# A change to a kernel

A Trainium2 kernel in Tile for eight cores. Each change is traced through the code before it is run; then its result is given, and at the end why.

## The inputs

From the reference program:

~~~python
D_MODEL = 1024
BATCH = 1
SEQ = 256
DEPTH = 1
MOBA_HEADS = 8
MOBA_HEAD_DIM = 64
MOBA_WIDTH = MOBA_HEADS * MOBA_HEAD_DIM
MOBA_BLOCK = 256
MOBA_TOPK = 3
MOBA_QCHUNK = 16
HGRN_HEADS = 4
HGRN_EXPAND = 128
HGRN_HEAD_DIM = 128
HGRN_WIDTH = HGRN_HEADS * HGRN_EXPAND
HGRN_CHUNK = 64
IN_SIZES = (MOBA_WIDTH, MOBA_WIDTH, MOBA_WIDTH,
            HGRN_WIDTH, HGRN_WIDTH, HGRN_WIDTH, HGRN_WIDTH,
            D_MODEL, D_MODEL)
IN_COLS = sum(IN_SIZES)
PEER_HEADS = 8
PEER_NKEYS = 128
PEER_EXPERTS = PEER_NKEYS * PEER_NKEYS
PEER_KEY_DIM = 128
PEER_HALF = PEER_KEY_DIM // 2
PEER_TOPK = 16
PEER_TOKEN_CHUNK = 512
DEEPNORM_ALPHA = (2.0 * DEPTH) ** 0.25
DEEPNORM_BETA = (8.0 * DEPTH) ** -0.25
LN_EPS = 1e-5
RMS_EPS = 1e-6
kernel_name = "hybrid_moba_hgrn2_peer_deepnorm_adaln"
F32 = jnp.float32
_drawn_inputs = setup_float32
def setup_float32(seed: int = 0) -> dict:
    key = jax.random.key(0)
    ks = jax.random.split(key, 20)
    D, L = D_MODEL, DEPTH
    n = jax.random.normal
    return {
        'x': n(ks[0], (BATCH, SEQ, D), F32),
        'c': n(ks[1], (BATCH, D), F32),
        'w_ada': n(ks[2], (L, D, 6 * D), F32) * (0.5 * D ** -0.5),
        'b_ada': n(ks[3], (L, 6 * D), F32) * 0.01,
        'w_in': n(ks[4], (L, D, IN_COLS), F32) * D ** -0.5,
        'w_branch_a': n(ks[5], (L, MOBA_WIDTH, D), F32) * (MOBA_WIDTH ** -0.5 * DEEPNORM_BETA),
        'w_branch_b': n(ks[6], (L, HGRN_WIDTH, D), F32) * (HGRN_WIDTH ** -0.5 * DEEPNORM_BETA),
        'w_out': n(ks[7], (L, D, D), F32) * (D ** -0.5 * DEEPNORM_BETA),
        'hgrn_lb': 1.0 + 0.1 * n(ks[8], (L + 1, HGRN_WIDTH), F32),
        'hgrn_norm_g': 1.0 + 0.01 * n(ks[9], (L, HGRN_WIDTH), F32),
        'ln1_g': 1.0 + 0.01 * n(ks[10], (L, D), F32),
        'ln1_b': 0.01 * n(ks[11], (L, D), F32),
        'peer_wq': n(ks[12], (L, D, PEER_HEADS * PEER_KEY_DIM), F32) * D ** -0.5,
        'peer_subkeys': n(ks[13], (L, PEER_HEADS, 2, PEER_NKEYS, PEER_HALF), F32) * PEER_HALF ** -0.5,
        'peer_u': n(ks[14], (L, PEER_EXPERTS, D), F32) * D ** -0.5,
        'peer_v': n(ks[15], (L, PEER_EXPERTS, D), F32) * DEEPNORM_BETA,
        'ln2_g': 1.0 + 0.01 * n(ks[16], (L, D), F32),
        'ln2_b': 0.01 * n(ks[17], (L, D), F32),
    }
def setup_float32(seed=0):
    import zlib
    import numpy as np
    out = dict(_drawn_inputs(seed))
    spreads = {}
    factors = {'b_ada': 5.304,
     'hgrn_lb': 23.841,
     'hgrn_norm_g': 200.0,
     'ln1_g': 66.909,
     'ln1_b': 66.349,
     'ln2_g': 194.414,
     'ln2_b': 188.271,
     'w_branch_a': 2.78}
    for name, (base, spread) in spreads.items():
        noise = np.random.default_rng([zlib.crc32(name.encode()), seed]).standard_normal(out[name].shape)
        drawn = base * np.exp(spread * noise) if base else spread * noise
        out[name] = __import__('jax').numpy.asarray(drawn.astype(out[name].dtype))
    for name, factor in factors.items():
        out[name] = (out[name] * factor).astype(out[name].dtype)
    return out
def setup_inputs():
    return {k: jnp.asarray(v).astype(jnp.bfloat16) for k, v in setup_float32(0).items()}
~~~

## The kernel

This version passes the check below. Lines that stand in the diff are not repeated here, as marked.

~~~python
import numpy as np
import ml_dtypes
import concourse.bass as bass
import concourse.tile as tile
from concourse import mybir
from concourse.kernels.custom_comms.mesh import (
    tile_mesh_allgather_device,
    tile_mesh_alltoall_device,
    tile_mesh_reducescatter_device,
)
ACT = mybir.ActivationFunctionType
OP = mybir.AluOpType
AX = mybir.AxisListType
BF = mybir.dt.bfloat16
F32 = mybir.dt.float32
# ... lines 16 to 21 stand in the diff
NC_ = sum(SEGLEN)
def input_shard_spec():
    return {
        "c": (None, ALL),
        "w_ada": (None, ALL, None),
        "w_branch_a": (None, None, ALL),
        "w_branch_b": (None, None, ALL),
        "w_out": (None, None, ALL),
        "hgrn_lb": (None, ("core_a", "core_b")),
        "hgrn_norm_g": (None, ALL),
        "peer_u": (None, ALL, None),
        "peer_v": (None, ALL, None),
    }
def _consts():
    c = np.zeros((128, 3, 128), np.float32)
    c[:, 0] = np.eye(128)
    c[:, 1] = np.arange(128)[None, :]
# ... lines 39 to 49 stand in the diff
        sl = 2.0 ** -(h + 1)
        for off, qt, nk in ((0, 0, 128), (128, 1, 256)):
            dist = (q + 128 * qt) - np.arange(nk)[None, :]
            bias[h, :, off:off + nk] = np.where(dist >= 0, -sl * dist, -1e30)
    bf = ml_dtypes.bfloat16
    return (np.concatenate([c.reshape(128, -1), d.reshape(128, -1)], 1).astype(bf),
            bias.reshape(1024, 384).astype(bf))
def kernel(tc, ins, outs):
    nc = tc.nc
    V, S, P, T = nc.vector, nc.scalar, nc.gpsimd, nc.tensor
    cst_np, bias_np = _consts()
# ... lines 61 to 67 stand in the diff
            tc.psum_pool(name="pa", bufs=4) as pa:
        def st(name, shape, dt=F32, tag=None):
            return sb.tile(shape, dt, name=name, tag=tag or name)
        def tr():
            return pt.tile([128, 1024], BF, name="trp", tag="tr")
        def mm():
# ... lines 74 to 138 stand in the diff
            n = j1 - j0
            ps = mm()
# ... lines 141 to 190 stand in the diff
        b = st("b", [128, 256])
        V.tensor_tensor_scan(b[:], rst[:], lf[:], 0.0, OP.mult, OP.add)
        b3 = b[:].rearrange("p (n t) -> p n t", n=4)
        dr = st("dr", [128, 4, 64])
        V.tensor_tensor(dr[:], b3, b3[:, :, 32:33].to_broadcast([128, 4, 64]), OP.subtract)
        drf = dr[:].rearrange("p n t -> p (n t)")
        dl = st("dl", [128, 4, 64])
        V.tensor_tensor(dl[:], b3[:, :, 63:64].to_broadcast([128, 4, 64]), b3, OP.subtract)
        e1 = st("e1", [128, 256])
        e2 = st("e2", [128, 256])
        e3 = st("e3", [128, 256])
        e4 = st("e4", [128, 256])
        S.activation(e1[:], drf, ACT.Exp)
        S.activation(e2[:], drf, ACT.Exp, scale=-1.0)
        S.activation(e3[:], b[:], ACT.Exp)
        S.activation(e4[:], dl[:].rearrange("p n t -> p (n t)"), ACT.Exp)
        qs_ = st("qs_", [128, 256])
        sig(qs_[:], p_q[:, 0:256])
        V.tensor_tensor(qs_[:], p_q[:, 0:256], qs_[:], OP.mult)
        qd = st("qd", [128, 256], BF)
        kd = st("kd", [128, 256], BF)
        qi = st("qi", [128, 256], BF)
        kl = st("kl", [128, 256], BF)
        V.tensor_tensor(qd[:], qs_[:], e1[:], OP.mult)
        V.tensor_tensor(kd[:], kk[:], e2[:], OP.mult)
        V.tensor_tensor(qi[:], qs_[:], e3[:], OP.mult)
        V.tensor_tensor(kl[:], kk[:], e4[:], OP.mult)
        p_n = acc()
        ivn = st("ivn", [128, 2, 192], BF)
        for a in range(2):
            for k in range(8):
                T.matmul(p_n[:, 256 * a:256 * a + 128], hT[:, k, 128 * a:128 * a + 128], win[:, k, 0:128], start=(k == 0), stop=(k == 7))
            for k in range(8):
                T.matmul(p_n[:, 256 * a + 128:256 * a + 192], hT[:, k, 128 * a:128 * a + 128], win[:, k, 384:448], start=(k == 0), stop=(k == 7))
        V.tensor_copy(ivn[:], p_n[:].rearrange("p (a n) -> p a n", a=2)[:, :, 0:192])
        p_gq = acc()
        projT(p_gq[:, 0:256], 192, 128)
# ... lines 228 to 234 stand in the diff
        V.tensor_tensor(gs[:], p_gq[0:64, 0:256], gs[:], OP.mult)
        V.tensor_scalar(gs[:], gs[:], prmT[0:64, 82:83], None, OP.mult)
        tkl = tr()
        for a in range(2):
            T.transpose(tkl[:, 128 * a:128 * a + 128], kl[:, 128 * a:128 * a + 128], ident)
        kln = st("kln", [128, 256], BF)
        V.tensor_copy(kln[:], tkl[:, 0:256])
# ... lines 242 to 258 stand in the diff
            T.matmul(p_a[:, 0:128], kd[:, 128 * a:128 * a + 128], qd[:, 128 * a:128 * a + 128], start=True, stop=True)
            am = wk.tile([128, 128], BF, name="am")
            V.scalar_tensor_tensor(am[:], p_a[:, 0:128], 3e38, hmask, OP.min, OP.mult)
            T.matmul(p_o[:, 128 * a:128 * a + 128], ivn[:, a, 0:128], am[:], start=True, stop=False)
            for n in (2 * a, 2 * a + 1):
                if n:
                    T.matmul(p_o[:, 64 * n:64 * n + 64], Sb[:, n - 1, :], qi[:, 64 * n:64 * n + 64], start=False, stop=(n % 2 == 1))
        osq = st("osq", [128, 256], BF)
        S.activation(osq[:], p_o[:, 0:256], ACT.Square)
        ones = st("ones", [128, 128], BF)
        V.memset(ones[:], 1.0)
        p_s = mm()
        T.matmul(p_s[:, 0:256], ones[:], osq[:], start=True, stop=True)
        eps_r = st("eps_r", [128, 1])
        V.memset(eps_r[:], 1e-6)
        eps_l = st("eps_l", [128, 1])
        V.memset(eps_l[:], 1e-5)
        rs = st("rs", [64, 256])
        S.activation(rs[:], p_s[0:64, 0:256], ACT.Ln, bias=eps_r[0:64], scale=1.0 / 128)
        S.activation(rs[:], rs[:], ACT.Exp, scale=-0.5)
# ... lines 279 to 298 stand in the diff
        pT = st("pT", [128, 384], BF)
        V.tensor_copy(pT[:], tp[:, 0:384])
        p_y = acc()
        T.matmul(p_y[64:128, 0:128], ivn[:, 0, 128:192], pT[:, 0:128], start=True, stop=True)
        T.matmul(p_y[64:128, 128:256], ivn[:, 0, 128:192], pT[:, 128:256], start=True, stop=False)
        T.matmul(p_y[64:128, 128:256], ivn[:, 1, 128:192], pT[:, 256:384], start=False, stop=True)
        V.tensor_copy(yab[64:128, :], p_y[64:128, 0:256])
        sga = st("sga", [128, 256])
        sgb = st("sgb", [128, 256])
        p_ga = acc()
        projT(p_ga[:, 0:256], 704, 128)
        sig(sga[:], p_ga[:, 0:256])
        p_gb = acc()
        projT(p_gb[:, 0:256], 832, 128)
        sig(sgb[:], p_gb[:, 0:256])
        yall = st("yall", [128, 8, 256], BF)
        tile_mesh_allgather_device(tc, yall[:], yab[:], "R p f -> S p R f", replica_groups=G)
        p_b = acc()
        p_a2 = acc()
        for s in range(8):
            T.matmul(p_b[:, 0:256], wab[0:64, s, :], yall[0:64, s, :], start=(s == 0), stop=(s == 7))
            T.matmul(p_a2[:, 0:256], wab[64:128, s, :], yall[64:128, s, :], start=(s == 0), stop=(s == 7))
        V.tensor_tensor(sga[:], sga[:], p_a2[:, 0:256], OP.mult)
        V.tensor_tensor(sgb[:], sgb[:], p_b[:, 0:256], OP.mult)
        mix = st("mix", [128, 256], BF)
        V.tensor_tensor(mix[:], sga[:], sgb[:], OP.add)
        mall = st("mall", [128, 8, 256], BF, "xn")
        tile_mesh_allgather_device(tc, mall[:], mix[:], "R p f -> S p R f", replica_groups=G)
# ... lines 327 to 335 stand in the diff
        gm = st("gm", [128, 8])
        bm = st("bm", [128, 8])
        V.tensor_scalar(adaT[:, 32:40], adaT[:, 32:40], 1.0, None, OP.add)
        V.tensor_tensor(gm[:], prmT[:, 48:56], adaT[:, 32:40], OP.mult)
        V.tensor_tensor(bm[:], prmT[:, 56:64], adaT[:, 32:40], OP.mult)
        V.tensor_tensor(bm[:], bm[:], adaT[:, 24:32], OP.add)
        xoT = st("xoT", [128, 8, 32])
        xtp = tr()
        for k in range(8):
            T.transpose(xtp[:, 32 * k:32 * k + 32], xo[:, 128 * k:128 * k + 128], ident[0:32, 0:32])
        V.tensor_scalar(xoT[:].rearrange("p k t -> p (k t)"), xtp[:, 0:256], ALPHA, None, OP.mult)
        onef = st("onef", [128, 128])
# ... lines 348 to 406 stand in the diff
            T.transpose(t_[:, 128 * h:128 * h + 128], sk[:, h, :], ident)
        V.tensor_copy(skT[:].rearrange("p h n -> p (h n)"), t_[:])
        p_q2 = acc()
        for h in range(8):
# ... lines 411 to 417 stand in the diff
        V.tensor_tensor(qhl[:, 1], qf[:], qhl[:, 0], OP.subtract)
        s12 = st("s12", [128, 2, 2, 128])
        for p in range(2):
            ps = mm()
            for h in range(8):
                for a in range(2):
                    T.matmul(ps[32 * (h % 4):32 * (h % 4) + 32, 128 * (h // 4):128 * (h // 4) + 128],
                             qhl[64 * p:64 * p + 64, a, h, :], skT[64 * p:64 * p + 64, h, :],
                             start=(a == 0), stop=(a == 1), tile_position=(64 * p, 32 * (h % 4)))
            S.activation(s12[:, p].rearrange("p g n -> p (g n)"), ps[:, 0:256], ACT.Copy)
        v16 = st("v16", [128, 2, 2, 16])
        i16 = st("i16", [128, 2, 2, 16], U32)
        def top16(val, idx, src, n):
            V.max(val[:, 0:8], src)
            V.max_index(idx[:, 0:8], val[:, 0:8], src)
            tmp = wk.tile([128, n], F32, name="mr%d" % n)
            V.match_replace(tmp[:], val[:, 0:8], src, -3e38)
            V.max(val[:, 8:16], tmp[:])
            V.max_index(idx[:, 8:16], val[:, 8:16], tmp[:])
        for p in range(2):
            for g in range(2):
# ... lines 439 to 444 stand in the diff
            for g in range(2):
                V.tensor_tensor(o[:, g].rearrange("p (a b) -> p a b", b=ln),
                                v16[:, 0, g, a0:a0 + cnt].unsqueeze(2).to_broadcast([128, cnt, ln]),
                                v16[:, 1, g, 0:ln].unsqueeze(1).to_broadcast([128, cnt, ln]), OP.add)
        best = st("best", [128, 2, 16])
        pos = st("pos", [128, 2, 16], U32)
        for g in range(2):
            top16(best[:, g], pos[:, g], cand[:, g], NC_)
# ... lines 453 to 537 stand in the diff
~~~

## The check

Each version is built for the chip and then run in the instruction-level simulator with its race detector on. The run must end, and the outputs must be finite and agree with the reference within bounds. A version can fail by a data race, a semaphore race, a deadlock, NaN or inf, wrong values, a read of memory that it has not written, or a refusal by the build. The simulator fills memory that was never written with NaN and refuses most reads of bytes that still belong to an earlier tile. Tile gives a tile its slot at its first write; tiles of one tag take their slots in the order in which the code first writes them, while other ready work may be reordered; a deadlock over slots is found when the kernel is built.

## Change 1, to the kernel above

~~~diff
--- before.py
+++ after.py
@@ -16,6 +16,7 @@
 U32 = mybir.dt.uint32
 G = [list(range(8))]
 ALPHA = 2.0 ** 0.25
+SYNC = mybir.DependencyInfo(mybir.DependencyClass.Sync, mybir.DependencyReason.DATA)
 ALL = ("core_a", "core_b", "hbm")
 SEGLEN = [16, 8, 5, 4, 3, 2, 2, 2] + [1] * 8
 START = [int(v) for v in np.concatenate([[0], np.cumsum(SEGLEN)[:-1]])]
@@ -39,11 +40,10 @@
     s = np.arange(128)[:, None]
     t = np.arange(128)[None, :]
     c[:, 2] = ((s // 64) == (t // 64)) & (s <= t)
-    d = np.zeros((128, 3, 16, 16), np.float32)
-    d[:, 0] = np.asarray(START)[None, None, :]
-    ln = np.asarray([0] + SEGLEN[:-1])
-    d[:, 1] = ln[None, None, :]
-    d[:, 2] = np.arange(16)[None, None, :]
+    d = np.zeros((128, 3, 16), np.float32)
+    d[:, 0] = np.asarray(START)[None]
+    d[:, 1] = np.asarray([0] + SEGLEN[:-1])[None]
+    d[:, 2] = np.arange(16)[None]
     bias = np.zeros((8, 128, 384), np.float32)
     q = np.arange(128)[:, None]
     for h in range(8):
@@ -61,7 +61,7 @@
     cst_d = nc.inline_tensor(cst_np, name="cst_np")
     bias_d = nc.inline_tensor(bias_np, name="bias_np")
     with tc.sbuf_pool(name="sb", bufs=1) as sb, \
-            tc.sbuf_pool(name="us", bufs=3) as us, \
+            tc.sbuf_pool(name="us", bufs=6) as us, \
             tc.sbuf_pool(name="wk", bufs=2) as wk, \
             tc.psum_pool(name="pt", bufs=2) as pt, \
             tc.psum_pool(name="pm", bufs=2) as pm, \
@@ -74,65 +74,55 @@
             return pm.tile([128, 512], F32, name="mmp", tag="mm")
         def acc():
             return pa.tile([128, 512], F32, name="accp", tag="acc")
-        pid = nc.sync.partition_id()
+        S.preload_act_table_set("natural_log_exp_and_others")
         cT = st("cT", [128, 1], BF)
         S.dma_start(out=cT[:], in_=ins["c"][0:1, :].rearrange("a p -> p a"))
         wada = st("wada", [128, 6144], BF, "big12")
         nc.sync.dma_start(out=wada[:, 0:2048], in_=ins["w_ada"][0, :, 0:2048])
         xn = st("xn", [128, 2, 1024], BF)
         S.dma_start(out=xn[:], in_=ins["x"][0].rearrange("(a p) d -> p a d", p=128))
-        cst = st("cst", [128, 384 + 768], BF)
+        cst = st("cst", [128, 432], BF)
         S.dma_start(out=cst[:], in_=cst_d[:, :])
+        pid = nc.sync.partition_id()
         ident = cst[:, 0:128]
         iota = cst[:, 128:256]
         hmask = cst[:, 256:384]
-        k3 = cst[:, 384:1152].rearrange("p (n k a) -> p n k a", n=3, k=16)
+        k3c = cst[:, 384:432].rearrange("p (n a) -> p n a", n=3)
         prm = st("prm", [128, 128], BF)
         V.memset(prm[:], 0.0)
+        bulk = []
+        def dep(later, earlier):
+            tc.add_manual_dep(later.ins, earlier.ins.name, SYNC, reason="load order")
+        def bload(out, in_, depth=3):
+            i = nc.sync.dma_start(out=out, in_=in_)
+            if len(bulk) >= depth:
+                dep(i, bulk[-depth])
+            bulk.append(i)
+            return i
         win = st("win", [128, 8, 960], BF, "big15")
         wsrc = ins["w_in"][0]
         def wload(col, off, n):
-            nc.sync.dma_start(out=win[:, :, col:col + n],
-                              in_=wsrc[:, bass.ds(off, n)].rearrange("(k p) n -> p k n", p=128))
+            bload(win[:, :, col:col + n], wsrc[:, bass.ds(off, n)].rearrange("(k p) n -> p k n", p=128))
         p64 = pid * 64
         p128 = pid * 128
         ph = (pid // 2) * 128
         po = (pid // 2) * 256 + 64 - p64
         wload(576, 2048 + ph, 128)
         wload(448, 1536 + ph, 128)
-        wload(0, 2560 + p64, 64)
-        wload(64, 2560 + po, 64)
-        wload(384, 1024 + p64, 64)
-        wload(256, p64, 64)
-        wload(320, 512 + p64, 64)
-        wload(192, 3072 + p64, 64)
-        wload(704, 3584 + p128, 128)
-        wload(832, 4608 + p128, 128)
-        bias = st("bias", [128, 384], BF)
-        nc.sync.dma_start(out=bias[:], in_=bias_d[bass.ds(p128, 128), :])
         for nm, r0, n in (("b_ada", 0, 48), ("ln1_g", 48, 8), ("ln1_b", 56, 8), ("ln2_g", 64, 8), ("ln2_b", 72, 8)):
             P.dma_start(out=prm[r0:r0 + n, :], in_=ins[nm][0].rearrange("(r p) -> r p", p=128))
         P.dma_start(out=prm[80:82, :], in_=ins["hgrn_lb"][:, :])
         P.dma_start(out=prm[82:83, 0:64], in_=ins["hgrn_norm_g"][:, :])
-        nc.sync.dma_start(out=wada[:, 2048:6144], in_=ins["w_ada"][0, :, 2048:6144])
-        xo = st("xo", [32, 1024], BF)
-        nc.sync.dma_start(out=xo[:], in_=ins["x"][0, bass.ds(pid * 32, 32), :])
-        wab = st("wab", [128, 8, 128], BF)
-        nc.sync.dma_start(out=wab[0:64], in_=ins["w_branch_b"][0].rearrange("(s p) n -> p s n", p=64))
-        nc.sync.dma_start(out=wab[64:128], in_=ins["w_branch_a"][0].rearrange("(s p) n -> p s n", p=64))
-        wout = st("wout", [128, 8, 128], BF)
-        nc.sync.dma_start(out=wout[:], in_=ins["w_out"][0].rearrange("(k p) n -> p k n", p=128))
-        sk = st("sk", [128, 8, 128], BF)
-        nc.sync.dma_start(out=sk[:], in_=ins["peer_subkeys"][0].rearrange("h p n d -> n h p d"))
-        wq = st("wq", [128, 8, 1024], BF, "big16")
+        def sig(dst, ps):
+            S.activation(dst, ps, ACT.Exp, scale=-1.0)
+            S.activation(dst, dst, ACT.Ln, bias=1.0)
+            S.activation(dst, dst, ACT.Exp, scale=-1.0)
         e0 = st("e0", [128, 1])
-        S.activation(e0[:], cT[:], ACT.Exp, scale=-1.0)
-        V.tensor_scalar(e0[:], e0[:], 1.0, None, OP.add)
-        V.reciprocal(e0[:], e0[:])
+        sig(e0[:], cT[:])
         cs = st("cs", [128, 1])
+        chl = st("chl", [128, 2], BF)
+        V.tensor_tensor(chl[:, 0:1], cT[:], e0[:], OP.mult)
         V.tensor_tensor(cs[:], cT[:], e0[:], OP.mult)
-        chl = st("chl", [128, 2], BF)
-        V.tensor_copy(chl[:, 0:1], cs[:])
         V.tensor_tensor(chl[:, 1:2], cs[:], chl[:, 0:1], OP.subtract)
         adaT = st("adaT", [128, 48])
         def ada_part(j0, j1, nm):
@@ -141,50 +131,98 @@
             for j in range(j0, j1):
                 T.matmul(ps[:, 2 * (j - j0):2 * (j - j0) + 2], wada[:, 128 * j:128 * j + 128], chl[:], start=True, stop=True)
             part = st("adap" + nm, [128, n])
-            V.tensor_reduce(part[:], ps[:, 0:2 * n].rearrange("p (j a) -> p j a", a=2), AX.X, OP.add)
+            pinst = V.tensor_reduce(part[:], ps[:, 0:2 * n].rearrange("p (j a) -> p j a", a=2), AX.X, OP.add)
             got = st("adag" + nm, [128, 8, n])
             tile_mesh_allgather_device(tc, got[:], part[:], "R p f -> S p R f", replica_groups=G)
             V.tensor_reduce(adaT[:, j0:j1], got[:].rearrange("p s j -> p j s"), AX.X, OP.add)
-        ada_part(0, 16, "a")
+            return pinst
+        pinst = ada_part(0, 16, "a")
+        wl = len(bulk)
+        wload(0, 2560 + p64, 64)
+        dep(bulk[-1], pinst)
+        wload(64, 2560 + po, 64)
+        wload(384, 1024 + p64, 64)
+        wload(256, p64, 64)
+        wload(320, 512 + p64, 64)
+        wload(192, 3072 + p64, 64)
+        bias = st("bias", [128, 384], BF)
+        bload(bias[:], bias_d[bass.ds(p128, 128), :])
+        wload(704, 3584 + p128, 128)
+        wload(832, 4608 + p128, 128)
+        wab = st("wab", [128, 8, 128], BF)
+        bload(wab[0:64], ins["w_branch_b"][0].rearrange("(s p) n -> p s n", p=64))
+        bload(wab[64:128], ins["w_branch_a"][0].rearrange("(s p) n -> p s n", p=64))
+        bload(wada[:, 2048:4096], ins["w_ada"][0, :, 2048:4096])
+        bload(wada[:, 4096:6144], ins["w_ada"][0, :, 4096:6144])
+        wout = st("wout", [128, 8, 128], BF)
+        bload(wout[:], ins["w_out"][0].rearrange("(k p) n -> p k n", p=128))
+        xo = st("xo", [32, 1024], BF)
+        bload(xo[:], ins["x"][0, bass.ds(pid * 32, 32), :])
+        usrc = ins["peer_u"][0].rearrange("(l p) d -> p l d", p=128)
+        uns = []
+        def uload(l):
+            un = us.tile([128, 1024], BF, name="un")
+            bload(un[:], usrc[:, l, :])
+            uns.append(un)
+        for l in range(6):
+            uload(l)
+        sk = st("sk", [128, 8, 128], BF)
+        bload(sk[:], ins["peer_subkeys"][0].rearrange("h p n d -> n h p d"))
+        wq = st("wq", [128, 8, 1024], BF, "big16")
+        wqsrc = ins["peer_wq"][0].rearrange("(k p) n -> p k n", p=128)
+        for k in range(8):
+            bload(wq[:, k, :], wqsrc[:, k, :])
+        for l in range(6, 16):
+            uload(l)
+        vt = st("vt", [128, 16, 1024], BF)
+        vsrc = ins["peer_v"][0].rearrange("(l p) d -> p l d", p=128)
+        for l in range(16):
+            bload(vt[:, l, :], vsrc[:, l, :])
+        k3 = st("k3", [128, 3, 16, 16], BF)
+        P.tensor_copy(k3[:], k3c.unsqueeze(3).to_broadcast([128, 3, 16, 16]))
+        iotaE = st("iotaE", [128, 128, 8], BF)
+        P.tensor_copy(iotaE[:], iota.unsqueeze(2).to_broadcast([128, 128, 8]))
+        ebase = st("ebase", [128, 32])
+        P.memset(ebase[:], float(np.e))
         ptp = tr()
         T.transpose(ptp[:, 0:128], prm[:], ident)
         prmT = st("prmT", [128, 84])
         V.tensor_copy(prmT[:], ptp[:, 0:84])
         V.tensor_tensor(adaT[:, 0:16], adaT[:, 0:16], prmT[:, 0:16], OP.add)
         V.tensor_scalar(adaT[:, 8:16], adaT[:, 8:16], 1.0, None, OP.add)
-        lb = st("lb", [128, 2])
+        lb = st("lb", [128, 3])
         V.tensor_tensor(lb[:, 0:1], prmT[:, 81:82], prmT[:, 80:81], OP.subtract)
-        S.activation(lb[:, 0:1], lb[:, 0:1], ACT.Exp)
-        V.tensor_scalar(lb[:, 0:1], lb[:, 0:1], 1.0, None, OP.add)
-        V.reciprocal(lb[:, 0:1], lb[:, 0:1])
+        V.tensor_scalar(lb[:, 0:1], lb[:, 0:1], -1.0, None, OP.mult)
+        sig(lb[:, 0:1], lb[:, 0:1])
         V.tensor_scalar(lb[:, 1:2], lb[:, 0:1], -1.0, 1.0, OP.mult, OP.add)
+        V.tensor_scalar(lb[:, 2:3], lb[:, 0:1], 1.0, None, OP.subtract)
         hT = st("hT", [128, 8, 256], BF)
-        for k in range(8):
+        for k4 in range(2):
             t_ = tr()
-            for a in range(2):
-                T.transpose(t_[:, 128 * a:128 * a + 128], xn[:, a, 128 * k:128 * k + 128], ident)
-            if k % 2 == 0:
-                V.tensor_scalar(hT[:, k, :], t_[:, 0:256], adaT[:, 8 + k:9 + k], adaT[:, k:k + 1], OP.mult, OP.add)
-            else:
-                S.activation(hT[:, k, :], t_[:, 0:256], ACT.Identity, bias=adaT[:, k:k + 1], scale=adaT[:, 8 + k:9 + k])
+            for k in range(4):
+                for a in range(2):
+                    T.transpose(t_[:, 256 * k + 128 * a:256 * k + 128 * a + 128],
+                                xn[:, a, 128 * (4 * k4 + k):128 * (4 * k4 + k) + 128], ident)
+            for kk_ in range(4):
+                k = 4 * k4 + kk_
+                src = t_[:, 256 * kk_:256 * kk_ + 256]
+                if k % 2 == 0:
+                    V.tensor_scalar(hT[:, k, :], src, adaT[:, 8 + k:9 + k], adaT[:, k:k + 1], OP.mult, OP.add)
+                else:
+                    S.activation(hT[:, k, :], src, ACT.Identity, bias=adaT[:, k:k + 1], scale=adaT[:, 8 + k:9 + k])
         def projT(ps, col, m):
             for k in range(8):
                 T.matmul(ps, win[:, k, col:col + m], hT[:, k, :], start=(k == 0), stop=(k == 7))
-        def sig(dst, ps):
-            S.activation(dst, ps, ACT.Exp, scale=-1.0)
-            V.tensor_scalar(dst, dst, 1.0, None, OP.add)
-            V.reciprocal(dst, dst)
         p_f = acc()
         projT(p_f[:, 0:256], 576, 128)
         p_q = acc()
         projT(p_q[:, 0:256], 448, 128)
         f = st("f", [128, 256])
         sig(f[:], p_f[:, 0:256])
-        V.tensor_scalar(f[:], f[:], lb[:, 1:2], lb[:, 0:1], OP.mult, OP.add)
         lf = st("lf", [128, 256])
-        S.activation(lf[:], f[:], ACT.Ln)
+        S.activation(lf[:], f[:], ACT.Ln, bias=lb[:, 0:1], scale=lb[:, 1:2])
         kk = st("kk", [128, 256])
-        V.tensor_scalar(kk[:], f[:], -1.0, 1.0, OP.mult, OP.add)
+        V.tensor_scalar(kk[:], f[:], lb[:, 2:3], lb[:, 1:2], OP.mult, OP.add)
         rst = st("rst", [128, 256])
         V.memset(rst[:], 1.0)
         V.memset(rst[:].rearrange("p (n t) -> p n t", n=4)[:, :, 0:1], 0.0)
@@ -228,7 +266,7 @@
         p_k = mm()
         projT(p_k[64:128, 0:256], 320, 64)
         qk = st("qk", [128, 2, 256], BF)
-        S.activation(qk[64:128, 0, :], p_gq[64:128, 0:256], ACT.Copy)
+        S.activation(qk[64:128, 0, :], p_gq[64:128, 0:256], ACT.Copy, scale=0.125)
         S.activation(qk[64:128, 1, :], p_k[64:128, 0:256], ACT.Copy)
         gs = st("gs", [64, 256])
         sig(gs[:], p_gq[0:64, 0:256])
@@ -242,17 +280,18 @@
         dec = st("dec", [128, 4])
         S.activation(dec[:], b3[:, :, 63], ACT.Exp)
         Sb = st("Sb", [128, 3, 128], BF)
-        Sf = st("Sf", [128, 3, 128])
+        Sf = st("Sf", [128, 128])
+        p_d = mm()
         for n in range(3):
-            p_d = mm()
             h0 = 64 * (n % 2)
             a = n // 2
-            T.matmul(p_d[:, 0:128], kln[h0:h0 + 64, 128 * a:128 * a + 128], ivn[h0:h0 + 64, a, 0:128], start=True, stop=True)
-            if n == 0:
-                V.tensor_copy(Sf[:, 0, :], p_d[:, 0:128])
-            else:
-                V.scalar_tensor_tensor(Sf[:, n, :], Sf[:, n - 1, :], dec[:, n:n + 1], p_d[:, 0:128], OP.mult, OP.add)
-            V.tensor_copy(Sb[:, n, :], Sf[:, n, :])
+            T.matmul(p_d[:, 128 * n:128 * n + 128], kln[h0:h0 + 64, 128 * a:128 * a + 128], ivn[h0:h0 + 64, a, 0:128], start=True, stop=True)
+        S.activation(Sb[:, 0, :], p_d[:, 0:128], ACT.Copy)
+        sd0 = st("sd0", [128, 128])
+        V.tensor_scalar(sd0[:], p_d[:, 0:128], dec[:, 1:2], None, OP.mult)
+        V.tensor_tensor(Sf[:], sd0[:], p_d[:, 128:256], OP.add)
+        S.activation(Sb[:, 1, :], Sf[:], ACT.Copy)
+        V.scalar_tensor_tensor(Sb[:, 2, :], Sf[:], dec[:, 2:3], p_d[:, 256:384], OP.mult, OP.add)
         p_o = acc()
         for a in range(2):
             p_a = mm()
@@ -279,20 +318,21 @@
         V.tensor_tensor(rs[:], rs[:], gs[:], OP.mult)
         yab = st("yab", [128, 256], BF)
         V.tensor_tensor(yab[0:64, :], p_o[0:64, 0:256], rs[:], OP.mult)
-        sc = st("sc", [128, 384])
-        for a, off, n in ((0, 0, 128), (1, 128, 256)):
-            p_sc = mm()
-            T.matmul(p_sc[:, 0:n], qk[64:128, 0, 128 * a:128 * a + 128], qk[64:128, 1, 0:n], start=True, stop=True)
-            V.scalar_tensor_tensor(sc[:, off:off + n], p_sc[:, 0:n], 0.125, bias[:, off:off + n], OP.mult, OP.add)
+        p_sc = mm()
+        segs = ((0, 0, 128), (1, 128, 256))
+        for a, off, n in segs:
+            T.matmul(p_sc[:, off:off + n], qk[64:128, 0, 128 * a:128 * a + 128], qk[64:128, 1, 0:n], start=True, stop=False)
+        for a, off, n in segs:
+            T.matmul(p_sc[:, off:off + n], ident, bias[:, off:off + n], start=False, stop=True)
         mx = st("mx", [128, 2])
         sm = st("sm", [128, 2])
         pr = st("pr", [128, 384], BF)
-        for a, off, n in ((0, 0, 128), (1, 128, 256)):
-            V.tensor_reduce(mx[:, a:a + 1], sc[:, off:off + n], AX.X, OP.max, negate=True)
-            S.activation(sc[:, off:off + n], sc[:, off:off + n], ACT.Exp, bias=mx[:, a:a + 1], accum_out=sm[:, a:a + 1])
+        for a, off, n in segs:
+            V.tensor_reduce(mx[:, a:a + 1], p_sc[:, off:off + n], AX.X, OP.max, negate=True)
+            S.activation(pr[:, off:off + n], p_sc[:, off:off + n], ACT.Exp, bias=mx[:, a:a + 1], accum_out=sm[:, a:a + 1])
         V.reciprocal(sm[:], sm[:])
-        for a, off, n in ((0, 0, 128), (1, 128, 256)):
-            V.tensor_scalar(pr[:, off:off + n], sc[:, off:off + n], sm[:, a:a + 1], None, OP.mult)
+        for a, off, n in segs:
+            V.tensor_scalar(pr[:, off:off + n], pr[:, off:off + n], sm[:, a:a + 1], None, OP.mult)
         tp = tr()
         for i in range(3):
             T.transpose(tp[:, 128 * i:128 * i + 128], pr[:, 128 * i:128 * i + 128], ident)
@@ -327,9 +367,9 @@
         p_out = acc()
         for k in range(8):
             T.matmul(p_out[:, 0:256], wout[:, k, :], mall[:, k, :], start=(k == 0), stop=(k == 7))
-        osend = st("osend", [128, 8, 32])
+        osend = st("osend", [128, 8, 32], F32, "e1")
         V.tensor_copy(osend[:].rearrange("p r t -> p (r t)"), p_out[:, 0:256])
-        orecv = st("orecv", [128, 8, 32])
+        orecv = st("orecv", [128, 8, 32], F32, "e2")
         tile_mesh_alltoall_device(tc, orecv[:], osend[:], replica_groups=G)
         ada_part(16, 48, "b")
         V.tensor_tensor(adaT[:, 16:48], adaT[:, 16:48], prmT[:, 16:48], OP.add)
@@ -348,59 +388,55 @@
         V.memset(onef[:], 1.0 / 1024)
         def bc(ap8):
             return ap8.unsqueeze(2).to_broadcast([128, 8, 32])
-        def layer_norm(r2, nm):
-            r = r2[:, :, 0, :]
-            V.tensor_tensor(r2[:, :, 1, :], r, r, OP.mult)
+        def layer_norm(r, nm, n, gain):
+            sq = st("sq" + nm, [128, 8, n], F32, {"1": "e4"}.get(nm))
+            S.activation(sq[:], r, ACT.Square)
+            red = st("red" + nm, [128, 2, n])
+            V.tensor_reduce(red[:, 0], r.rearrange("p k t -> p t k"), AX.X, OP.add)
+            V.tensor_reduce(red[:, 1], sq[:].rearrange("p k t -> p t k"), AX.X, OP.add)
             ps = mm()
-            for k in range(8):
-                T.matmul(ps[:, 0:64], onef[:], r2[:, k, :, :].rearrange("p a t -> p (a t)"), start=(k == 0), stop=(k == 7))
-            mv = st("mv" + nm, [128, 64])
-            V.tensor_copy(mv[:], ps[:, 0:64])
-            var = st("var" + nm, [128, 32])
-            V.tensor_tensor(var[:], mv[:, 0:32], mv[:, 0:32], OP.mult)
-            V.tensor_tensor(var[:], mv[:, 32:64], var[:], OP.subtract)
+            T.matmul(ps[:, 0:2 * n], onef[:], red[:].rearrange("p a t -> p (a t)"), start=True, stop=True)
+            mv = st("mv" + nm, [128, 2 * n])
+            V.tensor_copy(mv[:], ps[:, 0:2 * n])
+            var = st("var" + nm, [128, n])
+            V.tensor_tensor(var[:], mv[:, 0:n], mv[:, 0:n], OP.mult)
+            V.tensor_tensor(var[:], mv[:, n:2 * n], var[:], OP.subtract)
             S.activation(var[:], var[:], ACT.Ln, bias=eps_l[:])
             S.activation(var[:], var[:], ACT.Exp, scale=-0.5)
-            z = st("z" + nm, [128, 8, 32])
-            V.tensor_tensor(z[:], r, mv[:, 0:32].unsqueeze(1).to_broadcast([128, 8, 32]), OP.subtract)
-            V.tensor_tensor(z[:], z[:], var[:].unsqueeze(1).to_broadcast([128, 8, 32]), OP.mult)
-            return z
-        r2 = st("r2", [128, 8, 2, 32])
+            z = st("z" + nm, [128, 8, n], F32, {"1": "dr"}.get(nm))
+            V.tensor_tensor(z[:], r, mv[:, 0:n].unsqueeze(1).to_broadcast([128, 8, n]), OP.subtract)
+            zg = st("zg" + nm, [128, 8, n])
+            V.tensor_tensor(zg[:], z[:], gain.unsqueeze(2).to_broadcast([128, 8, n]), OP.mult)
+            rb = var[:].unsqueeze(1).to_broadcast([128, 8, n])
+            V.tensor_tensor(zg[:], zg[:], rb, OP.mult)
+            return z, zg, rb
+        r2 = st("r2", [128, 8, 32], F32, "e3")
         V.tensor_tensor(orecv[:], orecv[:], bc(adaT[:, 16:24]), OP.mult)
-        V.tensor_tensor(r2[:, :, 0, :], orecv[:], xoT[:], OP.add)
-        z1 = layer_norm(r2, "1")
-        h2 = st("h2", [128, 8, 32])
-        V.tensor_tensor(h2[:], z1[:], bc(gm[:]), OP.mult)
-        V.tensor_tensor(h2[:], h2[:], bc(bm[:]), OP.add)
+        V.tensor_tensor(r2[:], orecv[:], xoT[:], OP.add)
+        z1, h2, rb1 = layer_norm(r2[:], "1", 32, gm[:])
+        S.preload_act_table_set("gelu_and_others")
         h2hi = st("h2hi", [128, 8, 32], BF)
-        V.tensor_copy(h2hi[:], h2[:])
+        V.tensor_tensor(h2hi[:], h2[:], bc(bm[:]), OP.add)
         h2a = st("h2a", [128, 8, 256], BF, "hT")
         tile_mesh_allgather_device(tc, h2a[:], h2hi[:].rearrange("p k t -> p (k t)"), "R p f -> S p R f", replica_groups=G)
         hl = st("hl", [128, 8, 2, 32], BF)
-        V.tensor_copy(hl[:, :, 0, :], h2hi[:])
+        S.activation(hl[:, :, 0, :], h2hi[:], ACT.Copy)
+        V.tensor_tensor(h2[:], h2[:], bc(bm[:]), OP.add)
         V.tensor_tensor(hl[:, :, 1, :], h2[:], h2hi[:], OP.subtract)
-        x1 = st("x1", [128, 8, 32])
-        P.tensor_tensor(x1[:], z1[:], bc(prmT[:, 48:56]), OP.mult)
+        x1 = st("x1", [128, 8, 32], F32, "b")
+        P.tensor_tensor(x1[:], z1[:], rb1, OP.mult)
+        P.tensor_tensor(x1[:], x1[:], bc(prmT[:, 48:56]), OP.mult)
         P.tensor_tensor(x1[:], x1[:], bc(prmT[:, 56:64]), OP.add)
-        nc.sync.dma_start(out=wq[:], in_=ins["peer_wq"][0].rearrange("(k p) n -> p k n", p=128))
-        ut = st("ut", [128, 16, 8, 128], BF)
-        usrc = ins["peer_u"][0].rearrange("(l p) d -> p l d", p=128)
-        for i in range(8):
-            un = us.tile([128, 2, 1024], BF, name="un")
-            nc.sync.dma_start(out=un[:], in_=usrc[:, 2 * i:2 * i + 2, :])
-            for l in range(2):
-                t_ = tr()
-                for k in range(8):
-                    T.transpose(t_[:, 128 * k:128 * k + 128], un[:, l, 128 * k:128 * k + 128], ident)
-                dst = ut[:, 2 * i + l, :, :].rearrange("p k e -> p (k e)")
-                if l:
-                    V.tensor_copy(dst, t_[:])
-                else:
-                    S.activation(dst, t_[:], ACT.Copy)
-        vt = st("vt", [128, 16, 1024], BF)
-        vsrc = ins["peer_v"][0].rearrange("(l p) d -> p l d", p=128)
-        for i in range(4):
-            nc.sync.dma_start(out=vt[:, 4 * i:4 * i + 4, :], in_=vsrc[:, 4 * i:4 * i + 4, :])
+        ut = st("ut", [128, 16, 8, 128], BF, "ut")
+        for l in range(16):
+            t_ = tr()
+            for k in range(8):
+                T.transpose(t_[:, 128 * k:128 * k + 128], uns[l][:, 128 * k:128 * k + 128], ident)
+            dst = ut[:, l, :, :].rearrange("p k e -> p (k e)")
+            if l % 2:
+                V.tensor_copy(dst, t_[:])
+            else:
+                S.activation(dst, t_[:], ACT.Copy)
         skT = st("skT", [128, 8, 128], BF)
         t_ = tr()
         for h in range(8):
@@ -411,7 +447,7 @@
             for k in range(8):
                 T.matmul(p_q2[:, 64 * h:64 * h + 64], wq[:, k, 128 * h:128 * h + 128],
                          hl[:, k, :, :].rearrange("p a t -> p (a t)"), start=(k == 0), stop=(k == 7))
-        qf = st("qf", [128, 8, 32])
+        qf = st("qf", [128, 8, 32], F32, "qs_")
         V.tensor_reduce(qf[:], p_q2[:].rearrange("p (h a t) -> p h t a", h=8, a=2), AX.X, OP.add)
         qhl = st("qhl", [128, 2, 8, 32], BF)
         V.tensor_copy(qhl[:, 0], qf[:])
@@ -439,6 +475,13 @@
                 top16(v16[:, p, g], i16[:, p, g], s12[:, p, g], 128)
         if16 = st("if16", [128, 2, 2, 16])
         V.tensor_copy(if16[:], i16[:])
+        dif = st("dif", [128, 2, 16])
+        V.tensor_copy(dif[:, :, 0:1], if16[:, 0, :, 0:1])
+        V.tensor_tensor(dif[:, :, 1:16], if16[:, 0, :, 1:16], if16[:, 0, :, 0:15], OP.subtract)
+        difE = st("difE", [128, 2, 16, 16], BF, "sga")
+        i2E = st("i2E", [128, 2, 16, 16], BF, "sgb")
+        S.activation(difE[:], dif[:].unsqueeze(3).to_broadcast([128, 2, 16, 16]), ACT.Copy)
+        S.activation(i2E[:], if16[:, 1].unsqueeze(3).to_broadcast([128, 2, 16, 16]), ACT.Copy)
         cand = st("cand", [128, 2, NC_])
         for a0, cnt, ln in ((0, 1, 16), (1, 1, 8), (2, 1, 5), (3, 1, 4), (4, 1, 3), (5, 3, 2), (8, 8, 1)):
             o = cand[:, :, START[a0]:START[a0] + cnt * ln]
@@ -453,85 +496,110 @@
         posf = st("posf", [128, 2, 16])
         V.tensor_copy(posf[:], pos[:])
         jrow = st("jrow", [128, 3, 2, 16])
-        nb = st("nb", [128, 2])
+        posb = st("posb", [128, 2, 16], BF)
+        V.tensor_copy(posb[:], pos[:])
+        ge = st("ge", [128, 2, 16])
         zs = st("zs", [128, 2])
-        V.tensor_scalar(nb[:], best[:, :, 0], -1.0, None, OP.mult)
-        ge = st("ge", [128, 2, 16])
-        for g in range(2):
-            S.activation(ge[:, g], best[:, g], ACT.Exp, bias=nb[:, g:g + 1], accum_out=zs[:, g:g + 1])
+        P.tensor_tensor(ge[:], best[:], best[:, :, 0:1].to_broadcast([128, 2, 16]), OP.subtract)
+        P.tensor_tensor(ge[:].rearrange("p g k -> p (g k)"), ebase[:], ge[:].rearrange("p g k -> p (g k)"), OP.pow)
+        msk = st("msk", [128, 2, 16, 16], BF, "lf")
+        prd = st("prd", [128, 2, 16, 16], BF, "kk")
+        prd2 = st("prd2", [128, 2, 16, 16], BF, "f")
+        bst = st("bst", [128, 2, 16])
+        bsb = st("bsb", [128, 2, 16], BF)
+        sh = [128, 2, 16, 16]
+        def kb(ap):
+            return ap.unsqueeze(2).to_broadcast(sh)
+        def tb(i):
+            return k3[:, i].unsqueeze(1).to_broadcast(sh)
+        def asum(out, p):
+            V.tensor_reduce(out, p[:].rearrange("p g a k -> p g k a"), AX.X, OP.add)
+        V.tensor_tensor(msk[:], kb(posb[:]), tb(0), OP.is_ge)
+        V.tensor_tensor(prd[:], msk[:], tb(1), OP.mult)
+        asum(bst[:], prd)
+        V.tensor_tensor(bsb[:], posf[:], bst[:], OP.subtract)
+        V.tensor_tensor(prd2[:], msk[:], difE[:], OP.mult)
+        V.tensor_tensor(prd[:], kb(bsb[:]), tb(2), OP.is_equal)
+        V.tensor_tensor(prd[:], prd[:], i2E[:], OP.mult)
+        asum(jrow[:, 0], prd2)
+        asum(jrow[:, 1], prd)
+        V.tensor_reduce(zs[:], ge[:], AX.X, OP.add)
         V.reciprocal(zs[:], zs[:])
         V.tensor_tensor(jrow[:, 2], ge[:], zs[:].unsqueeze(2).to_broadcast([128, 2, 16]), OP.mult)
-        dif = st("dif", [128, 2, 16])
-        V.tensor_copy(dif[:, :, 0:1], if16[:, 0, :, 0:1])
-        V.tensor_tensor(dif[:, :, 1:16], if16[:, 0, :, 1:16], if16[:, 0, :, 0:15], OP.subtract)
-        msk = st("msk", [128, 2, 16, 16])
-        prd = st("prd", [128, 2, 16, 16])
-        bst = st("bst", [128, 2, 16])
-        def kb(ap):
-            return ap.unsqueeze(2).to_broadcast([128, 16, 16])
-        def ab(ap):
-            return ap.unsqueeze(1).to_broadcast([128, 16, 16])
-        for g in range(2):
-            V.tensor_tensor(msk[:, g], kb(posf[:, g]), k3[:, 0], OP.is_ge)
-            V.tensor_tensor(prd[:, g], msk[:, g], ab(dif[:, g]), OP.mult)
-            V.tensor_reduce(jrow[:, 0, g], prd[:, g], AX.X, OP.add)
-            V.tensor_tensor(prd[:, g], msk[:, g], k3[:, 1], OP.mult)
-            V.tensor_reduce(bst[:, g], prd[:, g], AX.X, OP.add)
-            V.tensor_tensor(bst[:, g], posf[:, g], bst[:, g], OP.subtract)
-            V.tensor_tensor(msk[:, g], kb(bst[:, g]), k3[:, 2], OP.is_equal)
-            V.tensor_tensor(prd[:, g], msk[:, g], ab(if16[:, 1, g]), OP.mult)
-            V.tensor_reduce(jrow[:, 1, g], prd[:, g], AX.X, OP.add)
         jT = st("jT", [128, 3, 32])
         V.transpose(jT[:].rearrange("p n t -> p (n t)"), jrow[:].rearrange("p n g k -> p (n g k)"))
-        gsend = st("gsend", [128, 8, 16, 32], BF, "big12")
-        for q in range(8):
-            o1 = wk.tile([128, 4, 128], BF, name="o1")
-            o2 = wk.tile([128, 4, 128], BF, name="o2")
-            for t in range(4):
-                tt = 4 * q + t
-                V.tensor_scalar(o1[:, t], iota, jT[:, 0, tt:tt + 1], None, OP.is_equal)
-                V.tensor_scalar(o2[:, t], iota, jT[:, 1, tt:tt + 1], jT[:, 2, tt:tt + 1], OP.is_equal, OP.mult)
-            ps = mm()
-            for t in range(4):
-                T.matmul(ps[:, 128 * t:128 * t + 128], o2[:, t], o1[:, t], start=True, stop=True)
-            S.activation(gsend[:, :, :, 4 * q:4 * q + 4].rearrange("p r l t -> p t (r l)"),
-                         ps[:].rearrange("p (t i) -> p t i", t=4), ACT.Copy)
-        grecv = st("grecv", [128, 8, 512], BF, "big16")
-        tile_mesh_alltoall_device(tc, grecv[:], gsend[:].rearrange("p r l t -> p r (l t)"), replica_groups=G)
-        ga_ = st("gelu", [128, 16, 8, 32], BF, "big15")
+        jb = st("jb", [128, 3, 32], BF)
+        V.tensor_copy(jb[:], jT[:])
+        grecv = []
+        for th in range(2):
+            gsend = st("gsend%d" % th, [128, 8, 16, 16], BF, ("big12", "gs1")[th])
+            for q in range(2):
+                t0 = 16 * th + 8 * q
+                o1 = wk.tile([128, 128, 8], BF, name="o1")
+                o2 = wk.tile([128, 128, 8], BF, name="o2")
+                def jr(n):
+                    return jb[:, n, t0:t0 + 8].unsqueeze(1).to_broadcast([128, 128, 8])
+                V.tensor_tensor(o1[:], iotaE[:], jr(0), OP.is_equal)
+                V.tensor_tensor(o2[:], iotaE[:], jr(1), OP.is_equal)
+                V.tensor_tensor(o2[:], o2[:], jr(2), OP.mult)
+                for q4 in range(2):
+                    ps = mm()
+                    for t in range(4):
+                        T.matmul(ps[:, 128 * t:128 * t + 128], o2[:, :, 4 * q4 + t], o1[:, :, 4 * q4 + t], start=True, stop=True)
+                    c0 = 8 * q + 4 * q4
+                    S.activation(gsend[:, :, :, c0:c0 + 4].rearrange("p r l t -> p t (r l)"),
+                                 ps[:].rearrange("p (t i) -> p t i", t=4), ACT.Copy)
+            gr = st("grecv%d" % th, [128, 8, 256], BF, ("yall", "xn")[th])
+            tile_mesh_alltoall_device(tc, gr[:], gsend[:].rearrange("p r l t -> p r (l t)"), replica_groups=G)
+            grecv.append(gr)
+        ga_ = st("gelu", [128, 2, 16, 8, 16], BF, "big15")
         for l2 in range(8):
             ps = acc()
             for l in range(2):
                 for k in range(8):
                     T.matmul(ps[:, 256 * l:256 * l + 256].rearrange("p (s t) -> p s t", s=8), ut[:, 2 * l2 + l, k, :],
                              h2a[:].rearrange("p s (k t) -> p s k t", k=8)[:, :, k, :], start=(k == 0), stop=(k == 7))
-            S.activation(ga_[:, 2 * l2:2 * l2 + 2].rearrange("p l s t -> p (l s t)"), ps[:], ACT.Gelu)
-        for l in range(16):
-            V.tensor_tensor(ga_[:, l], ga_[:, l], grecv[:].rearrange("p s (l t) -> p s l t", l=16)[:, :, l, :], OP.mult)
-        ysend = st("ysend", [128, 8, 8, 32], BF, "yall")
-        for j2 in range(4):
-            ps = acc()
-            for j in range(2):
-                for l in range(16):
-                    T.matmul(ps[:, 256 * j:256 * j + 256], vt[:, l, 128 * (2 * j2 + j):128 * (2 * j2 + j) + 128],
-                             ga_[:, l].rearrange("p s t -> p (s t)"), start=(l == 0), stop=(l == 15))
-            V.tensor_copy(ysend[:, :, 2 * j2:2 * j2 + 2, :].rearrange("p r j t -> p j r t"),
-                          ps[:].rearrange("p (j r t) -> p j r t", j=2, r=8))
-        yr = st("yr", [128, 256], BF)
-        tile_mesh_reducescatter_device(tc, yr[:], ysend[:].rearrange("p r j t -> p r (j t)"), "R p S f -> S p f", replica_groups=G)
-        r3 = st("r3", [128, 8, 2, 32], F32, "r2")
-        yf = st("yf", [128, 8, 32])
-        V.tensor_tensor(yf[:], yr[:].rearrange("p (j t) -> p j t", j=8), bc(adaT[:, 40:48]), OP.mult)
-        V.scalar_tensor_tensor(r3[:, :, 0, :], x1[:], ALPHA, yf[:], OP.mult, OP.add)
-        z2 = layer_norm(r3, "2")
-        V.tensor_tensor(z2[:], z2[:], bc(prmT[:, 64:72]), OP.mult)
-        zo = st("zo", [128, 8, 32], BF)
-        V.tensor_tensor(zo[:], z2[:], bc(prmT[:, 72:80]), OP.add)
-        zt = tr()
-        for k in range(8):
-            T.transpose(zt[0:32, 128 * k:128 * k + 128], zo[:, k, :], ident)
-        on = st("on", [32, 1024], BF)
-        V.tensor_copy(on[:], zt[0:32, :])
-        og = st("og", [32, 8, 1024], BF, "big16")
-        tile_mesh_allgather_device(tc, og[:], on[:], "R p f -> S p R f", replica_groups=G)
-        nc.sync.dma_start(out=outs[0][0].rearrange("(r t) d -> t r d", t=32), in_=og[:])
+            for l in range(2):
+                S.activation(ga_[:, :, 2 * l2 + l].rearrange("p h s t -> p s h t"),
+                             ps[:, 256 * l:256 * l + 256].rearrange("p (s h t) -> p s h t", s=8, h=2), ACT.Gelu)
+        S.preload_act_table_set("natural_log_exp_and_others")
+        for th in range(2):
+            hs = slice(16 * th, 16 * th + 16)
+            for l4 in range(2):
+                ls = slice(8 * l4, 8 * l4 + 8)
+                w_ = ga_[:, th, ls]
+                V.tensor_tensor(w_, w_, grecv[th][:].rearrange("p s (l t) -> p l s t", l=16)[:, ls], OP.mult)
+            ys = (acc(), acc())
+            for l in range(16):
+                for j in range(8):
+                    T.matmul(ys[j // 4][:, 128 * (j % 4):128 * (j % 4) + 128], vt[:, l, 128 * j:128 * j + 128],
+                             ga_[:, th, l].rearrange("p s t -> p (s t)"), start=(l == 0), stop=(l == 15))
+            ysend = st("ysend%d" % th, [128, 8, 8, 16], BF, ("xo", "wab")[th])
+            for j4 in range(2):
+                dst = ysend[:, :, 4 * j4:4 * j4 + 4, :].rearrange("p r j t -> p j r t")
+                src = ys[j4][:].rearrange("p (j r t) -> p j r t", j=4, r=8)
+                if j4:
+                    V.tensor_copy(dst, src)
+                else:
+                    S.activation(dst, src, ACT.Copy)
+            yr = st("yr%d" % th, [128, 128], BF)
+            tile_mesh_reducescatter_device(tc, yr[:], ysend[:].rearrange("p r j t -> p r (j t)"), "R p S f -> S p f", replica_groups=G)
+            def b16(ap8):
+                return ap8.unsqueeze(2).to_broadcast([128, 8, 16])
+            nm = "2%d" % th
+            yf = st("yf" + nm, [128, 8, 16])
+            r3 = st("r3" + nm, [128, 8, 16])
+            V.tensor_tensor(yf[:], yr[:].rearrange("p (j t) -> p j t", j=8), b16(adaT[:, 40:48]), OP.mult)
+            V.scalar_tensor_tensor(r3[:], x1[:, :, hs], ALPHA, yf[:], OP.mult, OP.add)
+            _, z2, _ = layer_norm(r3[:], nm, 16, prmT[:, 64:72])
+            zo = st("zo" + nm, [128, 8, 16], BF)
+            V.tensor_tensor(zo[:], z2[:], b16(prmT[:, 72:80]), OP.add)
+            zt = tr()
+            for k in range(8):
+                T.transpose(zt[0:16, 128 * k:128 * k + 128], zo[:, k, :], ident)
+            on = st("on" + nm, [16, 1024], BF, ("wout", "sk")[th])
+            V.tensor_copy(on[:, 0:512], zt[0:16, 0:512])
+            S.activation(on[:, 512:1024], zt[0:16, 512:1024], ACT.Copy)
+            og = st("og%d" % th, [16, 8, 1024], BF, ("big16", "ut")[th])
+            tile_mesh_allgather_device(tc, og[:], on[:], "R p f -> S p R f", replica_groups=G)
+            nc.sync.dma_start(out=outs[0][0].rearrange("(r h t) d -> h t r d", h=2, t=16)[th], in_=og[:])
~~~

### Trace

1. Hunks in order.
 - Constants: `d` shrinks to [128,3,16]; `cst` becomes [128,432]; `k3` is expanded on chip.
 - Pools: `us` goes to 6 buffers, each `un` to [128,1024].
 - Loads: `bload` chains SP loads at depth 3; order changes; `dep(bulk[-1], pinst)`.
 - `sig` becomes Exp/Ln/Exp; `lb` gains a third column; `lf` and `kk` are recomputed.
 - `hT`: four k-slices per `tr` tile.
 - State: three `p_d` products in one bank; `Sf` is single, `sd0` is new.
 - Attention: both score segments in one `p_sc` bank, bias added by matmul; `sc` goes.
 - Layer norm: free-axis reduce, then one `onef` matmul; tags reused (e1 to e4, dr, b, qs_).
 - PEER: bf16 index decode; `gsend`/`grecv` in halves; `ga_` layout; two `acc` banks `ys` with l outermost; output in halves.

2. Constants and `k3`. 3*128 + 3*16 = 432 columns, matching the tile. `k3c.unsqueeze(3)` gives [128,3,16,1], broadcast to [128,3,16,16]; axis 2 is the candidate row a and the last axis is k. `iotaE` and `ebase` are written by P before any use. All are SBUF, legal for P.

3. Does the load ring deadlock? `un` has 6 slots; loads 0 to 5 fill them, and load 6 waits for the transposes of `uns[0]`. Those need `ident`, a `tr` slot and earlier `tr` users, which need, among others, `xn`, `prm`, `xo` and, through `kl` and `pr`, the `win` and `bias` loads, all placed before load 6. `xo` is loaded before `uload(0)`; `sk` and `wq` precede load 6. Nothing that frees `un` 0 needs load 6 or `vt`. The chain `bulk[-3]` always points to an earlier load. `dep(bulk[-1], pinst)` waits on a reduce needing `wada[:, 0:2048]`, loaded outside the chain. No cycle.

4. Projections and gates. `sig` computes exp(-ln(1+e^-x)), which is the sigmoid. The old `lb[0]` was 1/(1+exp(d)); the new code negates d and applies sig, giving the same value. `lf = Ln(f*lb1 + lb0)` matches the old affine. `kk = f*(lb0-1) + (1-lb0)` = 1 - (f*lb1+lb0), as before. `hT`: k=0..3 occupies columns 256k to 256k+255, filling 1024 bf16 = 2048 bytes, one bank; transposes do not accumulate.

5. State products. Column ranges 0:128, 128:256, 256:384 of one `p_d`, each with `start=True, stop=True`. A later start clears bits but not data, per the Trainium skill's PSUM page, and no later matmul accumulates into an earlier range, so the data survives. `Sb[1] = p0*dec1 + p1`, `Sb[2] = Sf*dec2 + p2`: the old recurrence. Each VectorE instruction has one PSUM input.

6. Scores. The write order is
 `T.matmul(p_sc[:, off:off + n], qk..., start=True, stop=False)` for both segments, and only then
 `T.matmul(p_sc[:, off:off + n], ident, bias[:, off:off + n], start=False, stop=True)` for both.
 `p_sc` is one [128,512] F32 tile, 2048 bytes, one bank, all four quadrants. Do the two groups stay independent?
 - Trip 1: segment 0, start: bits of the bank cleared, columns 0:128 written with q·k, their bits set.
 - Trip 2: segment 1, start, columns 128:384: bits of the whole bank cleared again, including 0:128; bits of 128:384 set. Data in 0:128 remains.
 - Trip 3: ident·bias into 0:128, no start: bits clear, so the matmul overwrites. q·k for query tile 0 is lost.
 - Trip 4: ident·bias into 128:384: bits set, so it adds. Query tile 1 is right.
 The Trainium skill's PSUM page states this case: two groups open in one bank and quadrant cannot both use `first_mm`, and the first one's next matmul overwrites with no error.
 Tile 0 thus softmaxes the bias alone. The diagonal bias is 0 and masked entries are about -1e30, so max, exp, sum and reciprocal stay finite. The attention of tokens 0 to 127 ignores q and k in this printed order, since TensorE matmuls execute in program order. If the scheduler kept this printed order, the fault is certain; no data dependence invites it to pair each q·k with its bias.

7. Size of that effect. q·k/8 with unit-scale projections is of order 1, comparable with the bias slopes, so the weights of 128 tokens change substantially, and `w_branch_a` is scaled by 2.78. This is followed by a second place.

8. Layer norm. `red` sums over k per partition, then one `onef` matmul of 1/1024 sums over partitions: mean and mean square. `zg = z*gain*rstd`; `x1 = z1*rb1*g + b`. Tags: `r2` in e3, `sq1` in e4, `z1` in dr, `x1` in b; all [128,256] F32 size, with their old readers finished upstream by data flow. Closed.

9. Index decode. Positions are below the candidate count (16+8+5+4+3+2+2+2+8=50), exact in bf16; `difE` lies within ±127, exact. `tensor_reduce` outputs (`bst`, `jrow`) are F32. `kb` puts k last and `tb` puts a on axis 2, and the sum is over a: consistent. `ge = e**(best-max)` on P uses SBUF only. Gates become bf16 in `jb`, but `o2` was bf16 already.

10. One-hot products. Each `ps` group has start and stop on one matmul, so nothing accumulates across a clear. `gsend` half is 8*16*16 bf16 = 4096 bytes; `grecv` 8*256 bf16 = 4096, fitting yall and xn. `ga_` index order (h, l, s, t) matches its writer and the `p l s t` view. Closed.

11. Final product. `for l in range(16): for j in range(8): T.matmul(ys[j // 4][:, 128 * (j % 4):...], start=(l == 0), ...)`. Four groups per bank are open together.
 - l=0: j=0 starts; j=1, j=2, j=3 each clear the bank's bits. After l=0 only j=3's columns (and j=7's in the other bank) have bits set.
 - l=1: j=0,1,2 find clear bits and overwrite, losing the l=0 term; j=3 adds.
 - l=2 to 15: bits set, all add.
 So j = 0,1,2,4,5,6 lose the l=0 experts, one sixteenth of the sum, in both halves. Finite, wrong, silent. The old loop finished all l for one j before the next start.

12. Tail. `on` is [16,1024]; `og` is [16,8,1024]; the output view `(r h t) d -> h t r d` with index th matches token r*32+16*th+t. `ysend` halves are 2048 bytes, equal to `xo` and `wab`.

13. Weighing. No race, cycle or refusal was found in the printed lines. Two certain faults share one cause: an open group's bits are cleared by another start in its bank. The score bank is met first, dropping q·k for tile 0; the expert sum then drops l=0 in six of eight column blocks. Both give finite numbers, so the forecast is values outside the bounds.

Verdict before the run: it gives wrong values (chance of passing: 5 in 100).

### Result

The version failed with a data race.

~~~text
concourse.bass_interp.WorkerRaceCondition: Worker process crashed during simulation: 1 (exit code 1), 2 (exit code 1), 3 (exit code 1), 4 (exit code 1), 5 (exit code 1), 6 (exit code 1), 7 (exit code 1), 8 (exit code 1)
Worker 1 raised bass_rust.PsumBankConflict: PSUM bank conflict (core 0): PE WRITE(mmp_426) and the earlier PE WRITE(mmp_426) both use PSUM bank 2, partitions 0-31, and nothing orders them: the earlier instruction is PE instruction #200 and engine PE is only synchronized with PE instructions through #198. PSUM collision: two Tensor Engine matmuls from different row tiles (stationary operands at SBUF partitions 0 and 64, tiling mode 64x128) write the same PSUM bank quadrant (partitions 0-127 and 0-127) without ordering. The PE array runs different row tiles of one tiling mode concurrently; on tr [cut]
Prior Instruction I-427 :  PE Matmult out=[dt.float32@mmp_426_set:[[512, 128], [1, 128]]] in=[dt.bfloat16@ivn_356_set:[[384, 64], [1, 128]], dt.bfloat16@kln_420_set:[[256, 64], [1, 128]]] start_tensor_calc=True stop_tensor_calc=True tile_size=(64, 128) tile_position=(0, 0) ldweights=False  layer=timed_kernel
Current Instruction I-428 :  PE Matmult out=[dt.float32@mmp_426_set+128:[[512, 128], [1, 128]]] in=[dt.bfloat16@ivn_356_set+24576:[[384, 64], [1, 128]], dt.bfloat16@kln_420_set+16384:[[256, 64], [1, 128]]] start_tensor_calc=True stop_tensor_calc=True tile_size=(64, 128) tile_position=(64, 0) ldweights=False  layer=timed_kernel
Prior Instruction Traceback:
File "kernel.py", line 288, in kernel
T.matmul(p_d[:, 128 * n:128 * n + 128], kln[h0:h0 + 64, 128 * a:128 * a + 128], ivn[h0:h0 + 64, a, 0:128], start=True, stop=True)
~~~

## Trying a fix

PE #200 writes `mmp_426` at column 128 from row tile 64, mode 64x128; the prior write uses row tile 0, and PE is synchronized only through #198. These are n=1 and n=0: `h0 = 64 * (n % 2)` gives 0, 64, 0, and the change moved `p_d = mm()` outside the loop, into one bank. The message is cut after "on tr". Here each row tile gets its own bank: n=1 gets `p_e`; n=0 and n=2 share row tile 0. No other printed matmul pair repeats this slip. Steps 6 and 11 name a second fault: open groups whose bits another start clears. One bias matmul must open all 384 score columns before q·k adds; each j must finish its l sum before the next j starts.

~~~diff
--- before.py
+++ after.py
@@ -283,12 +283,13 @@
         Sf = st("Sf", [128, 128])
         p_d = mm()
+        p_e = mm()
         for n in range(3):
             h0 = 64 * (n % 2)
             a = n // 2
-            T.matmul(p_d[:, 128 * n:128 * n + 128], kln[h0:h0 + 64, 128 * a:128 * a + 128], ivn[h0:h0 + 64, a, 0:128], start=True, stop=True)
+            T.matmul((p_d, p_e, p_d)[n][:, 128 * n:128 * n + 128], kln[h0:h0 + 64, 128 * a:128 * a + 128], ivn[h0:h0 + 64, a, 0:128], start=True, stop=True)
         S.activation(Sb[:, 0, :], p_d[:, 0:128], ACT.Copy)
         sd0 = st("sd0", [128, 128])
         V.tensor_scalar(sd0[:], p_d[:, 0:128], dec[:, 1:2], None, OP.mult)
-        V.tensor_tensor(Sf[:], sd0[:], p_d[:, 128:256], OP.add)
+        V.tensor_tensor(Sf[:], sd0[:], p_e[:, 128:256], OP.add)
         S.activation(Sb[:, 1, :], Sf[:], ACT.Copy)
         V.scalar_tensor_tensor(Sb[:, 2, :], Sf[:], dec[:, 2:3], p_d[:, 256:384], OP.mult, OP.add)
@@ -321,8 +322,7 @@
         p_sc = mm()
         segs = ((0, 0, 128), (1, 128, 256))
+        T.matmul(p_sc[:, 0:384], ident, bias[:], start=True, stop=False)
         for a, off, n in segs:
-            T.matmul(p_sc[:, off:off + n], qk[64:128, 0, 128 * a:128 * a + 128], qk[64:128, 1, 0:n], start=True, stop=False)
-        for a, off, n in segs:
-            T.matmul(p_sc[:, off:off + n], ident, bias[:, off:off + n], start=False, stop=True)
+            T.matmul(p_sc[:, off:off + n], qk[64:128, 0, 128 * a:128 * a + 128], qk[64:128, 1, 0:n], start=False, stop=True)
         mx = st("mx", [128, 2])
         sm = st("sm", [128, 2])
@@ -571,6 +571,6 @@
                 V.tensor_tensor(w_, w_, grecv[th][:].rearrange("p s (l t) -> p l s t", l=16)[:, ls], OP.mult)
             ys = (acc(), acc())
-            for l in range(16):
-                for j in range(8):
+            for j in range(8):
+                for l in range(16):
                     T.matmul(ys[j // 4][:, 128 * (j % 4):128 * (j % 4) + 128], vt[:, l, 128 * j:128 * j + 128],
                              ga_[:, th, l].rearrange("p s t -> p (s t)"), start=(l == 0), stop=(l == 15))
~~~

Row tiles 0 and 64 now write different banks, so the reported pair is gone. `p_d` and `p_e` fill both `pm` slots, and `p_a` waits only for their readers, which need no later slot. The score matmuls still mix a 128-row and a 64-row mode in one bank, which the detector may object to. The bias start covers all 384 columns, and each j sum closes alone. A race in later code that the early stop hid is the main remaining risk. Chance of passing: 68 in 100.

The patched version stopped with an error in the simulator.

~~~text
concourse.bass_interp.WorkerFailure: Worker process crashed during simulation: 1 (exit code 1), 2 (exit code 1), 3 (exit code 1), 4 (exit code 1), 5 (exit code 1), 6 (exit code 1), 7 (exit code 1), 8 (exit code 1)
Worker 1 raised RuntimeError: I-470: start=False matmul into mmp_467 outside an open accumulation group in that PSUM bank (none started, already stopped, or the data belongs to another group): missing start=True?
(The other workers' errors are in this exception's `raised`, and on stderr.)
~~~

### A second try, on top of the first

The first try cleared the row-tile race: the run passes the `p_d` and `p_e` products. Its score patch fell short. In the first message `mmp_426` was followed by I-427 and I-428, its first two matmuls. By the same count `mmp_467` is likely `p_sc`: I-468 is the bias matmul that opens 384 columns, I-469 the q·k of segment 0, I-470 that of segment 1. I-469 carries `stop=True` and closes the group of the bank, so I-470 with `start=False` finds none open. The group must stay open until its last matmul: stop belongs to a=1 alone. The `p_o` chain does this for one start over 128 columns: n=2 does not stop, n=3 does. In the expert sum each start and stop bounds one j, so it stays.

~~~diff
--- before.py
+++ after.py
@@ -324,5 +324,5 @@
         T.matmul(p_sc[:, 0:384], ident, bias[:], start=True, stop=False)
         for a, off, n in segs:
-            T.matmul(p_sc[:, off:off + n], qk[64:128, 0, 128 * a:128 * a + 128], qk[64:128, 1, 0:n], start=False, stop=True)
+            T.matmul(p_sc[:, off:off + n], qk[64:128, 0, 128 * a:128 * a + 128], qk[64:128, 1, 0:n], start=False, stop=(a == 1))
         mx = st("mx", [128, 2])
         sm = st("sm", [128, 2])
~~~

The group opens with the bias, takes q·k at a=0 while open and closes at a=1, so I-470 finds it open. Both segments then hold q·k plus bias. A read of segment 0 before the stop of segment 1 might be refused: its columns never carry a stop, but those of n=2 in `p_o` carry none either and are read. The later half of the kernel has not yet run with this change, and the expert sum could show another fault. Chance of passing: 70 in 100.

The patched version passed the check.

The run confirms that the separate banks end the race and that the score group stays open through a=1; the patched version was not run on a chip. It cures the fault. The j loop outside l gives up the change's l-outermost order, and no run tested that hunk alone. The first try misread the message: PE #200 is the earlier write, I-427, at column 0 from row tile 0; the write at column 128 from row tile 64 is the current one, I-428. Two of its demands are too strong. "One bias matmul must open all 384 score columns before q·k adds": finishing each segment, q·k and then its bias, before the next start would also do. "each j must finish its l sum before the next j starts": by the `first_mm` rule one start per bank, on the first matmul issued there, would also do on a chip.

## Why change 1 failed

The deciding rule is in the message and in the Trainium skill's PSUM page: different row tiles of one tiling mode may not write one bank quadrant at once, disjoint columns included, and software must order them.

Before the change each n called `mm()`. With `bufs=2`, two live tiles never shared a bank, and a slot was reused only after the earlier tile's readers released it.

A chip would be harmed: that page measures error 1004 at four or more fp32 columns per matmul, and these write 128.

The first try's run adds a rule of the simulator: a matmul with `start=False` needs a group still open in its bank, and a `stop=True` closes it even for columns that have not had their last matmul. On a trn2 chip `last_mm` has no observable effect, so the second try's move of the `stop` changes no result there; it only satisfies the simulator. The cure of the race is the first try's second bank.

The trace in hindsight. Step 5 went wrong. It closed the shared bank with "no later matmul accumulates into an earlier range, so the data survives", testing only the written bits and not whether three writes in one queue can collide. Step 6's "TensorE matmuls execute in program order" does not answer it: these row tiles still need ordering between them.

Step 13 is false in "No race, cycle or refusal was found in the printed lines": the state products race, so its forecast of values outside the bounds was wrong too. Of the two faults it names the score bank does come first, but the state products precede both.

Steps 6 and 11 follow from the page's `first_mm` rule, but no run reached those lines as the change wrote them, so their wrong values were not seen. By the simulator's group rule both would likely have stopped the run with an error instead, at the latest where a `start=False` matmul comes after a `stop=True` in its bank. Step 11's "silent" and step 13's forecast of values outside the bounds therefore fit a chip, not this check. The patched version lacks both faults: the score bank has one start, and each j of the expert sum ends before the next start in its bank.

To carry over. When a change packs several matmuls with K below 128 (64 here) into one PSUM tile, check the start partition of each stationary operand: different row tiles of one tiling mode that write the same bank quadrant need different banks or an ordering between them, even for disjoint columns. Check this separately from which `start` clears which written bits, and, for the simulator, put the `stop` of a shared group on its last matmul only.
